# A change to a kernel

A Trainium2 kernel in raw Bass. Each change is traced through the code before it is run; then its result is given, and at the end why.

## The inputs

From the reference program:

~~~python
D_MODEL = 1024
BATCH = 1
SEQ = 256
DEPTH = 1
HEAD_DIM = 64
MIX_WIDTH = D_MODEL
ATT_HEADS = 8
GDN_HEADS = 8
ATT_WIDTH = ATT_HEADS * HEAD_DIM
GDN_WIDTH = GDN_HEADS * HEAD_DIM
MOBA_BLOCK = 256
MOBA_TOPK = 3
MOBA_QCHUNK = 32
GDN_CHUNK = 64
CONV_WIDTH = 4
D_FF = 4 * D_MODEL
REL_BUCKETS = 32
REL_MAX_EXACT = 16
REL_MAX_DIST = 128
EPS = 1e-6
IN_SIZES = [ATT_WIDTH, ATT_WIDTH, ATT_WIDTH, 3 * GDN_WIDTH, GDN_WIDTH, GDN_HEADS, GDN_HEADS]
IN_COLS = sum(IN_SIZES)
CONV_WIDTH_2 = D_MODEL
CONV_K = 3
RET_HEADS = 4
RET_QK_DIM = D_MODEL // RET_HEADS
RET_V_DIM = 2 * RET_QK_DIM
RET_QK = RET_HEADS * RET_QK_DIM
RET_V = RET_HEADS * RET_V_DIM
CHUNK = 128
ROPE_BASE = 10000.0
D_FF_2 = -(-8 * D_MODEL // (3 * 256)) * 256
IN_SIZES_2 = (CONV_WIDTH_2, CONV_WIDTH_2, CONV_WIDTH_2, RET_QK, RET_QK, RET_V, RET_V, D_MODEL, D_MODEL)
N_IN = sum(IN_SIZES_2)
_drawn_inputs = setup_inputs
def setup_inputs(seed=0):
    out = dict(first_inputs(seed))
    for name, value in second_inputs(seed + 1).items():
        if name != "x":
            out[name + "_2"] = value
    return out
def setup_inputs(seed=0):
    import zlib
    import numpy as np
    out = dict(_drawn_inputs(seed))
    spreads = {}
    factors = {'g_ret_2': 6.306, 'g_ffn_2': 3.732}
    for name, (base, spread) in spreads.items():
        noise = np.random.default_rng([zlib.crc32(name.encode()), seed]).standard_normal(out[name].shape)
        drawn = base * np.exp(spread * noise) if base else spread * noise
        out[name] = __import__('jax').numpy.asarray(drawn.astype(out[name].dtype))
    for name, factor in factors.items():
        out[name] = (out[name] * factor).astype(out[name].dtype)
    return out
~~~

## The kernel

This version passes the check below. Parts that the changes do not touch are left out, as marked.

~~~python
import math
from contextlib import ExitStack
import numpy as np
import concourse.bass as bass
from concourse import mybir
F32 = mybir.dt.float32
FR = mybir.dt.float32r
ALU = mybir.AluOpType
ACT = mybir.ActivationFunctionType
AXX = mybir.AxisListType.X
EPS = 1e-6
S = 256
D = 1024
RR = 3
HR = 4
AHEAD = 2
U = 2048
NEG = -1e30
def buckets():
    d = np.arange(256)
# ... lines 21 to 26 stand in the diff
    i = np.arange(128)[:, None]
    j = np.arange(128)[None, :]
    low = (i // (2 * s) == j // (2 * s)) & (i // s % 2 == 1) & (j // s % 2 == 0)
    return (low | (i == j)).astype(np.float32)
# ... lines 31 to 102 left out
PLAN = plan()
# ... lines 104 to 109 left out
NSM = _at
class Line:
    def __init__(self, sem):
        self.sem, self.at, self.strict = sem, {}, False
    def begin(self, e):
        self.e, self.n, self.met, self.arrivals = e, 0, {}, {}
    def tick(self, *names):
        self.n += 1
        for name in names:
            self.at[name] = self.n
        return 1
    def mark(self, name):
        self.at[name] = self.n
    def wait_ge(self, by, name):
        value = by.at[name] if self.strict else by.at.get(name, 1)
        if value and self.met.get(by, 0) < value:
            self.met[by] = value
            self.e.wait_ge(by.sem, value)
    def wait_dma(self, sem, value=16):
        if self.arrivals.get(sem, 0) < value:
            self.arrivals[sem] = value
            self.e.wait_ge(sem, value)
# ... lines 132 to 138 left out
def rep(a, m):
    return a.unsqueeze(1).broadcast_to([128, m, a.shape[1]])
# ... lines 141 to 144 left out
def halves(a):
    return a.rearrange("p (a s) -> p a s", a=2)
# ... lines 147 to 158 left out
def memory(nc, top):
    M = Memory()
    def sb(stack, name, shape, dt=F32):
        return stack.enter_context(nc.sbuf_tensor("t_" + name, shape, dt))
    M.banks = top.enter_context(nc.psum_tensor("banks", [128, 8, 512], F32))
    M.bank = [M.banks[:, i, :] for i in range(8)]
    M.raw = sb(top, "raw", [128, RR, U])
    M.wh = sb(top, "wh", [128, HR, U], FR)
    M.wl = sb(top, "wl", [128, HR, U], FR)
    M.hx = sb(top, "hx", [128, 8, 2, S], FR)
    M.hh, M.hl = M.hx[:, :, 0, :], M.hx[:, :, 1, :]
    M.x = sb(top, "x", [128, 2, D])
    M.xt = sb(top, "xt", [128, 2, D])
    M.ident = sb(top, "ident", [128, 128])
    M.small = sb(top, "small", [128, 256])
    st = M.st = sb(top, "st", [128, 128])
    M.half = sb(top, "half", [128, 128])
    hold = sb(top, "hold", [128, 2048])
    M.wbc = hold[:, 0:1024]
    M.rest = M.wbc.rearrange("p (i n) -> p i n", i=2)
    M.junk, M.junk2 = hold[:, 1024:1536], hold[:, 1536:2048]
    M.ms, M.mp, M.part, M.xpart = st[:, 0:2], st[:, 2:4], st[:, 4:8], st[:, 8:12]
    M.lg, M.sp = st[:, 16:24], st[:, 24:32]
    M.mv, M.rs = st[:, 40:44].rearrange("p (n w) -> p n w", w=2), st[:, 44:46]
    with ExitStack() as p1:
        cin = M.cin = sb(p1, "cin", [128, 12, S + 3])
        cout = M.cout = sb(p1, "cout", [128, 12, S])
        tm = M.tm = sb(p1, "tm", [128, 2, 1536])
        kb = M.kb = sb(p1, "kb", [128, 2, 512])
        M.dU = sb(p1, "dU", [128, 16, 128])
# ... lines 189 to 197 stand in the diff
        M.nearby = M.xt[:].rearrange("p t (s n) -> p (t s) n", n=128)
        M.XT = M.xt[:, 0, :].rearrange("p (s n) -> p s n", n=64)
        fold = tab[:, 7:10, :].rearrange("p a n -> p (a n)")
        M.levels = [fold[:, 64 * l:64 * l + 64] for l in range(len(LEVELS))]
        M.same64, M.eye64 = fold[:, 192:256], fold[:, 256:320]
        M.kT = cout1[:, 0:1024].rearrange("p (j s) -> p j s", j=4)
        M.kq = cout1[:, 1024:3072].rearrange("p (j c w n) -> p j c w n", j=4, c=2, w=2)
        M.kd = tm[:, 0, 0:512]
        M.triu, M.nstrict, M.ones, M.near, M.same, delta, M.cap = (tab[:, i, :] for i in range(7))
        M.delta = delta[:, 0:BASE]
        M.ab = M.dU[:, 0:2, :].rearrange("p a n -> p (a n)")
        M.sa, M.eb = (gs[:, i:i + 16].rearrange("p (c h) -> p c h", c=2) for i in (0, 16))
        M.sa1, M.eb1, M.sn = gs[:, 0:16], gs[:, 16:32], gs[:, 32:48]
        M.ea, M.beta, M.graw, M.gcum = gs[:, 48:56], gs[:, 56:72], gs[:, 72:88], gs[:, 88:104]
        M.eg, M.kdx, M.rn, M.so = gs[:, 104:120], gs[:, 120:136], gs[:, 136:168], gs[:, 176:192]
        M.ab_ = M.ng8[:, 0:128].rearrange("p (s i) -> p s i", i=BASE)
        M.xc = M.ng8[:, 128:256].rearrange("p (s i) -> p s i", i=BASE)
        M.pr = M.ng8[:, 256:384].rearrange("p (s i) -> p s i", i=BASE)
        M.co = M.sq[:, 1024:2048]
        M.Ug = [heads(kb[:, g, :]) for g in range(2)]
        M.zt = cout1[:, 0:1024].rearrange("p (c n) -> p c n", c=2)
        M.vn, M.S1 = tm[:, 1, 0:512], tm[:, 1, 512:768]
        M.o_all = M.sq[:, 0:1024].rearrange("p (c n) -> p c n", c=2)
        M.qs, M.r1 = M.sq[:, 1024:1536], M.sq[:, 1536:2048]
        M.osq = kb[:].rearrange("p c n -> p (c n)")
        with ExitStack() as pa:
            M.qT = sb(pa, "qT", [128, 4, S])
            M.kTa = sb(pa, "kTa", [128, 4, S])
            M.va = sb(pa, "va", [128, 2, 512])
            M.P = sb(pa, "P", [128, 2, 384])
            M.PT = sb(pa, "PT", [128, 2, 384])
            M.T = sb(pa, "T", [128, 2, 384])
# ... lines 230 to 235 left out
        M.up = sb(p2, "up", [128, 2, 512])
        M.tail = sb(p2, "tail", [128, 2, 512])
        M.rl = sb(p2, "rl", [128, 2, 512])
        M.sqb = sb(p2, "sqb", [128, 2, 512])
        M.mh = sb(p2, "mh", [128, 6, S], FR)
        M.ml = sb(p2, "ml", [128, 6, S], FR)
    with ExitStack() as p3:
        M.ya = sb(p3, "ya", [128, 2, D])
        M.Dm = sb(p3, "Dm", [128, 4, 512])
        M.vv = sb(p3, "vv", [128, 2, 512])
# ... lines 246 to 253 left out
            M.rope = sb(pc, "rope", [128, 2, S])
            M.ra = sb(pc, "ra", [128, 2, 2, 512])
            M.dist = M.ra[:, 0, :, :]
        M.gt = sb(p3, "gt", [128, 4, S])
        M.rt = sb(p3, "rt", [128, 2, 512])
        M.ry = sb(p3, "ry", [128, 4, S])
        M.rh = sb(p3, "rh", [128, 4, S], FR)
        M.rlo = sb(p3, "rlo", [128, 4, S], FR)
        M.sg = sb(p3, "sg", [128, 2, 2, 512])
        M.gh = sb(p3, "gh", [128, 8, S], FR)
        M.gl_ = sb(p3, "gl_", [128, 8, S], FR)
        M.bn = sb(p3, "bn", [128, 2, 8])
    with ExitStack() as p4:
        M.gl = sb(p4, "gl", [128, 2, 512])
        M.gsum = sb(p4, "gsum", [128, 2, 512])
        M.usum = sb(p4, "usum", [128, 2, 512])
        M.gtail = sb(p4, "gtail", [128, 2, 512])
        M.utail = sb(p4, "utail", [128, 2, 512])
        M.fh = sb(p4, "fh", [128, 4, S], FR)
        M.fl = sb(p4, "fl", [128, 4, S], FR)
    return M
def build(nc, A, out):
    with ExitStack() as top:
        M = memory(nc, top)
        PE, AC, DV, PO = (Line(top.enter_context(nc.semaphore(n + "_done"))) for n in ("pe", "act", "dve", "pool"))
# ... lines 279 to 285 stand in the diff
        bank, st, gs, tab, ident = M.bank, M.st, M.gs, M.tab, M.ident
        acc = [[0, 1], [2, 3]]
        TAPS = [("tap", a, 3) for a in range(8)]
        def par(name):
            a, w = SM[name]
            return M.small[:, a:a + w]
        def tensor(e):
            q = PE
            q.begin(e)
            free, turn, unit = [None] * 8, [0], [0]
            def take(tile, b=None):
                if b is None:
                    b = 4 + turn[0] % 4
                    turn[0] += 1
                at[tile] = b
                return b
            def opened(b):
                if free[b]:
                    q.wait_ge(*free[b])
            def drain(b, by, name):
                free[b] = (by, name)
            def next_unit():
                i = unit[0]
                unit[0] += 1
                return i
            def all_of(by, name):
                return lambda k: q.wait_ge(by, name)
            def transpose(o, i):
                q.wait_dma(LD["ident"])
                return e.transpose(o, i, ident[:])
            def b_unit(tile, arrived, by, name, kind="B", to=None, mid=None, halved=False):
                b, i = take(tile, to), next_unit()
                assert PLAN[i][0] == kind, (i, PLAN[i], tile)
                h = i % HR
                nt = 1 if kind == "Z" else 2
                q.wait_ge(*((AC, ("hi", i, 0)) if halved else (DV, ("lo", i))))
                opened(b)
                def steps(ks, ns):
                    return [(c, k, n) for k in ks for c in range(nt) for n in ns]
                if halved:
                    order = steps(range(4), (0, 1)) + steps(range(4), (2,)) + steps(range(4, 8), range(3))
                else:
                    order = [(c, k, n) for c in range(nt) for k in range(8) for n in range(3)]
                for n_, (c, k, n) in enumerate(order):
                    if halved and n_ == 8 * nt:
                        q.wait_ge(DV, ("lo", i, 0))
                    elif halved and n_ == 12 * nt:
                        q.wait_ge(DV, ("lo", i))
                    arrived(k)
                    w, a = ((0, 0), (0, 1), (1, 0))[n]
                    if halved:
                        first, last = n_ == 0, n_ == len(order) - 1
                    else:
                        first, last = k == 0 and n == 0, k == 7 and n == 2
                    m = e.matmul(bank[b][:, c * S:c * S + S],
                                 W[w][:, h, k * 128 * nt + c * 128:k * 128 * nt + c * 128 + 128],
                                 H[a][:, k, :], start=first, stop=last, skip_group_check=halved)
                    if n_ == len(order) - 1:
                        m.then_inc(q.sem, q.tick(tile, ("unit", i)))
                    if mid and n_ == 23:
                        mid()
                drain(b, by, name)
# ... lines 348 to 370 left out
                        m.then_inc(q.sem, q.tick(tile, ("unit", i)))
# ... lines 372 to 398 left out
                                m.then_inc(q.sem, q.tick((name, t), *[("unit", i)] * t))
                    if n_ in hooks:
                        hooks[n_]()
            def a_pair(name, act, arrived, ks, outs, hooks={}, ahead=0):
# ... lines 403 to 406 left out
                steps = [(0, kk, n, c) for kk in range(2) for n in range(3) for c in range(2)]
# ... lines 408 to 410 left out
                for t, n_ in order:
                    u, kk, n, c = steps[n_]
# ... lines 413 to 423 left out
                        m.then_inc(q.sem, q.tick((name, t, c), *[("unit", i0 + 1)] * (t * c)))
                    elif kk == 1 and n == 2 and c == 1:
                        m.then_inc(q.sem, q.tick(*[("unit", i0)] * t))
# ... lines 427 to 433 left out
                    drain(outs[t][0], *drains[t])
            def constants(n):
# ... lines 436 to 458 stand in the diff
                assert PLAN[i0][0] == PLAN[i0 + 1][0] == "C"
                for t in range(2):
                    bs = [take(("turn", g, t, 0), 2 * t), take(("turn", g, t, 1), 2 * t + 1),
                          take(("turn", g, t, 2)), take(("turn", g, t, 3))]
                    for p, b in enumerate(bs):
                        opened(b)
                        for k in tiles_of(p):
                            q.wait_ge((DV, AC)[p // 2], ("xn", g, t, p // 2))
                            m = transpose(bank[b][:, place(k)[1]], M.xt[:, t, k * 128:k * 128 + 128])
                        m.then_inc(q.sem, q.tick(("turn", g, t, p)))
                        drain(b, DV, ("xl", g, t, tiles_of(p)[1]))
                    bo = take(("first", g, t))
                    opened(bo)
                    for k in range(8):
                        q.wait_ge(DV, ("lo", i0 + k // 4))
                        for n, (a, w) in enumerate(((0, 0), (0, 1), (1, 0))):
                            q.wait_ge(DV, ("xl", g, t, k))
# ... lines 476 to 478 left out
                            if n == 2 and k == 3:
                                m.then_inc(q.sem, q.tick(*[("unit", i0)] * t))
# ... lines 481 to 497 stand in the diff
                q.wait_ge(AC, "ab")
# ... lines 499 to 504 stand in the diff
                    opened(b)
                    for a in range(4):
# ... lines 507 to 509 left out
                    drain(b, AC, ("sq" if w < 2 else "tm", w, c))
            def queries_and_keys():
# ... lines 512 to 520 stand in the diff
                    q.wait_ge(DV, "graw")
                    e.matmul(bank[b][:, 0:16], M.triu, M.graw, start=True, stop=True)
                    e.matmul(bank[b][:, 16:32], M.ones, M.graw, start=True, stop=True).then_inc(q.sem, q.tick("sums"))
                    drain(b, DV, "kdx0")
# ... lines 525 to 544 left out
                    m.then_inc(q.sem, q.tick(("kT", c, w)))
                    drain(b, AC, ("kT", c, w))
# ... lines 547 to 553 stand in the diff
                    r = slice(64 * w, 64 * w + 64)
                    e.matmul(bank[b][:, 0:128], M.qT[r, p, 0:128], M.kTa[r, p, 0:128], start=True, stop=True)
                for w, b in enumerate(bs):
                    r = slice(64 * w, 64 * w + 64)
                    e.matmul(bank[b][:, 128:384], M.qT[r, p, 128:256], M.kTa[r, p, :], start=True,
                             stop=True).then_inc(q.sem, q.tick(("S", 2 * p + w)))
# ... lines 560 to 581 left out
            for g in range(0, 8, 2):
                bs = [take(("KQ", g + w), None if g < 4 else g + w - 4) for w in range(2)]
# ... lines 584 to 634 left out
                    m.then_inc(q.sem, q.tick(("U", l, g)))
# ... lines 636 to 694 left out
            def after_state():
# ... lines 696 to 713 left out
                for which in range(2):
                    bs = [take(("onto", which, w)) for w in range(2)]
# ... lines 716 to 830 left out
            for h in range(4):
# ... lines 832 to 836 left out
                bs = [take(("rv", h, n), None if h else n) for n in range(2)]
# ... lines 838 to 888 left out
                    m.then_inc(q.sem, q.tick(("turn", "ffn", t, p)))
                    drain(b, DV, ("xl", "ffn", t, tiles_of(p)[1]))
# ... lines 891 to 922 left out
                        m.then_inc(q.sem, q.tick((tile, 0), ("unit", i)))
# ... lines 924 to 939 left out
        def scalar(e):
            q = AC
            q.begin(e)
            done, unit = [0], [0]
            def hi(upto):
                while done[0] < min(upto + 1, len(PLAN)):
# ... lines 946 to 949 left out
                    q.wait_dma(raw_in[r], 16 * (i // RR + 1))
                    if i >= HR:
                        q.wait_ge(PE, ("unit", i - HR))
                    e.copy(M.wh[:, h, 0:n], M.raw[:, r, 0:n]).then_inc(q.sem, q.tick(("hi", i)))
# ... lines 954 to 969 stand in the diff
            q.at["junk"] = 0
            def norm_x(g, t):
                norm_half(g, t, 0)
                norm_half(g, t, 1)
            def norm_half(g, t, c):
                q.wait_ge(DV, ("add", g, t, c))
                square_of(M.x[:, t, cols(c)], M.xpart[:, 2 * t + c:2 * t + c + 1], ("xsq", g, t, c))
            def scale_x(g, t):
# ... lines 978 to 990 stand in the diff
                if k % 4 >= 2:
                    q.wait_ge(DV, ("xl", g, t, k - 2))
                e.activation(M.hh[:, k, t * 128:t * 128 + 128], bank[at["turn", g, t, p]][:, c], ACT.Copy,
                             scale=w[:, k:k + 1]).then_inc(q.sem, q.tick(("xh", g, t, k)))
            def between(g, w, taken, dst):
                def squares(t, c):
                    q.wait_ge(PE, (("mix" if g == "mlp" else "mlp"), t, c))
                    if (t, c) == (1, 1):
                        q.wait_ge(DV, ("m", g, t, c))
                    square_of(bank[2 * t + c][:], M.part[:, 2 * t + c:2 * t + c + 1], ("psq", g, t, c))
# ... lines 1001 to 1013 left out
                for t in range(2):
                    q.wait_ge(PE, ("first", g, t))
                    e.copy(dst[:, t, :], bank[at["first", g, t]][:]).then_inc(q.sem, q.tick(taken(t)))
# ... lines 1017 to 1034 stand in the diff
                o = M.cout[:, 2 * u:2 * u + 2, :]
                e.activation(o, o, ACT.Silu).then_inc(q.sem, q.tick(("silu", u)))
            def token_major(w):
                for c in range(2):
                    b = at["tm", w, c]
                    q.wait_ge(PE, ("tm", w, c))
                    e.copy(M.tm[:, c, w * 512:w * 512 + 512], bank[b][:]).then_inc(q.sem, q.tick(("tm", w, c)))
# ... lines 1042 to 1047 left out
            for u in range(6):
# ... lines 1049 to 1052 left out
                elif u == 0:
                    q.wait_ge(DV, "sn0")
                    e.activation(M.sn, M.sn, ACT.Exp).then_inc(q.sem, q.tick("sn1"))
                    q.wait_ge(DV, "eb")
                    e.activation(M.eb1, M.eb1, ACT.Exp, scale=-1.0).then_inc(q.sem, q.tick("eb1"))
                    q.wait_dma(LD["small"])
# ... lines 1059 to 1084 stand in the diff
                e.activation((M.qT, M.kTa)[u // 2][:, 2 * (u % 2):2 * (u % 2) + 2, :], halves(bank[at["qk", u]][:]),
                             ACT.Copy, scale=(0.125, 1.0)[u // 2]).then_inc(q.sem, q.tick(("qk", u)))
            next_unit()
            token_major(2)
# ... lines 1089 to 1095 stand in the diff
            for c in range(2):
                for w, dst in enumerate((M.kT[:, :, c * 128:c * 128 + 128], M.kq[:, :, c, 0, :], M.kq[:, :, c, 1, :])):
                    q.wait_ge(PE, ("kT", c, w))
                    e.copy(dst, quarters(bank[at["kT", c, w]][:])).then_inc(q.sem, q.tick(("kT", c, w)))
# ... lines 1100 to 1114 left out
            def att_out(p):
                q.wait_ge(PE, ("PV", p))
                q.wait_ge(PE, "w_in read")
                e.copy(M.hh[:, p, :], bank[3][:, 0:256]).then_inc(q.sem, q.tick(("oh", p)))
            for i in range(2):
                q.wait_ge(PE, ("co", i))
                e.copy(M.co[:, i * 512:i * 512 + 512], bank[i][:]).then_inc(q.sem, q.tick(("co", i)))
            next_unit()
            att_exp(0)
# ... lines 1124 to 1130 stand in the diff
            for g in range(2):
                q.wait_ge(PE, ("Xt", g))
                e.copy(M.X[:, 8 * g:8 * g + 8, :], heads(bank[at["Xt", g]][:])).then_inc(q.sem, q.tick(("X", 0, g)))
# ... lines 1134 to 1170 left out
            def gated_norm(c, name):
                q.wait_ge(DV, name)
                e.activation(M.osq[:, c * 512:c * 512 + 512], M.o_all[:, c, :], ACT.Square,
                             scale=0.125).then_inc(q.sem, q.tick(("osq", c)))
# ... lines 1175 to 1355 left out
        def vector(e):
            q = DV
            q.begin(e)
            done, unit = [0], [0]
            def lo(upto):
                while done[0] < min(upto + 1, len(PLAN)):
# ... lines 1362 to 1365 left out
                    q.wait_dma(raw_in[r], 16 * (i // RR + 1))
                    q.wait_ge(AC, ("hi", i))
                    e.tensor_tensor(M.wl[:, h, 0:n], M.raw[:, r, 0:n], M.wh[:, h, 0:n].bitcast(F32),
                                    ALU.subtract).then_inc(q.sem, q.tick(("lo", i)))
            def next_unit():
                lo(unit[0] + AHEAD)
                unit[0] += 1
# ... lines 1373 to 1379 stand in the diff
                                ALU.subtract).then_inc(q.sem, q.tick(("lo", i, p), *[("lo", i)] * p))
            def tt(o, a, b, op, *names):
                return e.tensor_tensor(o, a, b, op).then_inc(q.sem, q.tick(*names))
            def ts(o, a, s1, s2, op0, op1, *names):
                if op1 is None:
                    return e.tensor_scalar(o, a, s1, None, op0).then_inc(q.sem, q.tick(*names))
                return e.tensor_scalar(o, a, s1, s2, op0, op1).then_inc(q.sem, q.tick(*names))
            def stt(o, a, s, b, op0, op1, *names):
                return e.scalar_tensor_tensor(out=o, in0=a, scalar=s, in1=b, op0=op0,
                                              op1=op1).then_inc(q.sem, q.tick(*names))
            def norm_x(g, t):
                q.wait_ge(AC, ("xsq", g, t, 1))
                stt(M.ms[:, t:t + 1], M.xpart[:, 2 * t:2 * t + 1], EPS, M.xpart[:, 2 * t + 1:2 * t + 2], ALU.add,
                    ALU.add, ("ms", g, t))
# ... lines 1394 to 1406 stand in the diff
                    q.wait_ge(AC, ("xh", g, t, k))
                    stt(M.hl[:, k, t * 128:t * 128 + 128], bank[at["turn", g, t, p]][:, c], w[:, k:k + 1],
                        M.hh[:, k, t * 128:t * 128 + 128].bitcast(F32), ALU.mult, ALU.subtract, ("xl", g, t, k))
# ... lines 1410 to 1428 left out
            def between(g, w, arrived):
# ... lines 1430 to 1443 left out
                scale_x(g, 1)
                trailing_of_x(g, 1, range(8), w)
                lo_half(0)
# ... lines 1447 to 1453 stand in the diff
                e.scalar_tensor_tensor(out=M.junk2, in0=M.x[:, t, cols(0)], scalar=1.0 / 1024, in1=M.x[:, t, cols(0)],
                                       op0=ALU.mult, op1=ALU.mult, accum_out=M.xpart[:, 2 * t:2 * t + 1]).then_inc(
# ... lines 1456 to 1477 stand in the diff
                next_unit()
                if u == 0:
# ... lines 1480 to 1489 left out
                elif u == 5:
                    for c in range(2):
                        for w in range(2):
                            q.wait_ge(AC, ("sq", w, c))
                    e.tensor_reduce(M.rn, heads(M.sq), AXX, ALU.add).then_inc(q.sem, q.tick("rn0"))
# ... lines 1495 to 1507 stand in the diff
                    q.wait_ge(q, "gc")
                    tt(M.kdx, bank[b][:, 16:32], M.gcum, ALU.subtract, "kdx0")
                elif u == 3:
# ... lines 1511 to 1914 left out
        def gpsimd(e):
            q = PO
            q.begin(e)
            def tt(o, a, b, op, *names):
                return e.tensor_tensor(o, a, b, op).then_inc(q.sem, q.tick(*names))
# ... lines 1920 to 1922 left out
            def rstd(g, t):
                q.wait_ge(DV, ("ms", g, t))
                root(M.ms[:, t:t + 1], ("rstd", g, t))
            def load_T(h):
                skew, dst = A["skew"], M.Ts[h % 4]
                q.wait_dma(LD["skew"])
                if h >= 4:
                    q.wait_ge(DV, ("P", h - 4))
                e.dma_start(dst[:, 128:384], bass.AP(skew.tensor, h * 128 * 384 + 127,
                                                     [[383, 128], [1, 256]])).then_inc(LD[f"T{h}"], 16)
                e.dma_start(dst[:, 0:128], bass.AP(skew.tensor, h * 128 * 384 + 255,
                                                   [[383, 128], [1, 128]])).then_inc(LD[f"T{h}"], 16)
# ... lines 1935 to 1938 left out
            e.dma_start(M.rb, A["rbT"]).then_inc(LD["rbT"], 16)
            rstd("in", 0)
            rstd("in", 1)
            e.dma_start(tab[:], A["tab"].rearrange("p (a n) -> p a n", n=128)).then_inc(LD["tab"], 16)
            q.wait_ge(DV, "row")
            e.dma_start(A["scr"], M.rrow).then_inc(LD["scr"], 16)
            q.wait_dma(LD["scr"])
# ... lines 1946 to 1951 stand in the diff
                o = heads(M.tm[:, c, 1024:1536])
                q.wait_ge(AC, ("tm", 2, c))
                q.wait_ge(DV, "beta")
                tt(o, o, bc(M.beta[:, 8 * c:8 * c + 8], 64), ALU.mult, ("vb", c))
            for c in range(2):
                z = heads(M.zz[:, c, :])
# ... lines 1958 to 1968 stand in the diff
            e.dma_start(M.wbc, A["post_mix"].partition_broadcast(128)).then_inc(LD["post_mix"], 16)
            for c in range(2):
# ... lines 1971 to 1986 left out
            for h in range(4):
                for w, dst in enumerate((M.qr, M.kr)):
                    va, vb = halves(M.ra[:, w, 0, :]), halves(M.ra[:, w, 1, :])
# ... lines 1990 to 2011 left out
        def sync(e):
# ... lines 2013 to 2015 left out
            def weights(i):
                r = i % RR
                if i >= RR:
# ... lines 2019 to 2028 stand in the diff
                    q.wait_ge(by, ("out", t))
                    e.dma_start(out[t * 128:t * 128 + 128, a], M.xt[:, t, a]).then_inc(s_out, 16)
# ... lines 2031 to 2041 left out
def kernel(**inputs):
# ... lines 2043 to 2045 left out
    W = np.empty((len(PLAN), 128, U), np.float32)
# ... lines 2047 to 2057 left out
    small = np.empty((128, NSM), np.float32)
    def put(name, a):
        small[:, SM[name][0]:SM[name][0] + SM[name][1]] = a
    for name, key in (("pre_mix", "pre_mix_norm"), ("pre_mlp", "pre_mlp_norm"), ("g_mix", "g_mix_2"),
                      ("g_ffn", "g_ffn_2"), ("g_ret", "g_ret_2")):
        put(name, g[key][0].reshape(-1, 128).T)
    put("conv1", g["conv_w"][0].reshape(4, 12, 128).transpose(2, 1, 0).reshape(128, 48))
    put("conv2", g["w_conv_2"][0].reshape(3, 8, 128).transpose(2, 1, 0).reshape(128, 24))
# ... lines 2066 to 2074 stand in the diff
        "post_mlp": np.ascontiguousarray(g["post_mlp_norm"][0]),
        "g_final": np.ascontiguousarray(g["g_final_2"]),
    }
    nc = bacc.Bacc("TRN2", target_bir_lowering=False, num_devices=1)
    A = {n: nc.dram_tensor("in_" + n, a.shape, F32, kind="ExternalInput").ap() for n, a in arrays.items()}
# ... lines 2080 to 2085 left out
~~~

## The check

Each version is built for the chip and then run in the instruction-level simulator with its race detector on. The run must end, and the outputs must be finite and agree with the reference within bounds. A version can fail by a data race, a semaphore race, a deadlock, NaN or inf, wrong values, a read of memory that it has not written, or a refusal by the build. The simulator fills memory that was never written with NaN and refuses most reads of bytes that still belong to an earlier tile. The race detector takes semaphore waits and drains, with what follows from them, as order. Queue order serves between TensorE's matmuls and transposes, except in the row-tile case below; on another engine it does not order a compute instruction's write after an earlier compute instruction's read, whatever the distance. It also counts as data races, when nothing orders them, two engines on one PSUM bank and 32-partition quadrant, reads included; two matmuls from different row tiles of one tiling mode into one bank and quadrant; and two Pool instructions in which different Q7 cores both read or both write the same 16 partitions, the cores being counted from each operand's start partition. A wait on an engine's compute instruction covers its earlier compute instructions. Most reads of SBUF or PSUM bytes last written under another tensor's name are refused, padding included.

## Change 1, to the kernel above

~~~diff
--- before.py
+++ after.py
@@ -21,6 +21,8 @@
     large = 16 + (np.log(np.maximum(d, 1).astype(np.float32) / np.float32(16))
                   / np.float32(math.log(128 / 16)) * np.float32(16)).astype(np.int32)
     return np.where(d < 16, d, np.minimum(large, 31))
+SPLIT = 3
+BY_VECTOR = (0, 5)
 BASE = 8
 LEVELS = (8, 16, 32)
 def level_mask(s):
@@ -189,9 +191,11 @@
         M.AT = hold[:].rearrange("p (s n) -> p s n", n=128)
         tab = M.tab = sb(p1, "tab", [128, 10, 128])
         gs = M.gs = sb(p1, "gs", [128, 256])
+        M.rbc = sb(p1, "rbc", [128, S])[:]
         cin1 = cin[:].rearrange("p a b -> p (a b)")
         cout1 = cout[:].rearrange("p a s -> p (a s)")
         M.ng8 = kb[:, 0, 0:384]
+        M.xT = cout1[:, 0:8 + 8 * S]
         M.X = cin1[:, 0:1024].rearrange("p (s n) -> p s n", s=16)
         M.sq = cin1[:, 0:2048]
         M.zz = cin1[:, 2048:3072].rearrange("p (t n) -> p t n", t=2)
@@ -279,7 +283,8 @@
         raw_in = [top.enter_context(nc.semaphore(f"raw_in{i}")) for i in range(RR)]
         LD = {n: top.enter_context(nc.semaphore("in_" + n)) for n in (
             "x0", "x1", "small", "ident", "tab", "onehot", "neg", "rbT", "scr", "skew", "post_mix", "post_mlp",
-            "dist", "rope", "g_final", *(f"T{h}" for h in range(8)))}
+            "dist", "rope", "g_final", "xTa", "xTb", *(f"T{h}" for h in range(8)),
+            *(f"W{i}a" for i in range(SPLIT)))}
         s_out = top.enter_context(nc.semaphore("out_written"))
         at = {}
         H, W = (M.hh, M.hl), (M.wh, M.wl)
@@ -436,23 +441,6 @@
                 q.wait_ge(PO, "half")
                 for i in range(n):
                     e.matmul(bank[3][:, 0:128], M.half[:], M.half[:], start=True, stop=True)
-            def turn_x(g):
-                bs = [take(("turn", g, p)) for p in range(4)]
-                for b in bs:
-                    opened(b)
-                for t in range(2):
-                    for p, b in enumerate(bs):
-                        for kk in range(2):
-                            k = 2 * p + kk
-                            q.wait_ge((DV, AC)[p // 2], ("xn", g, t, p // 2))
-                            m = transpose(bank[b][:, kk * S + t * 128:kk * S + t * 128 + 128],
-                                          M.xt[:, t, k * 128:k * 128 + 128])
-                            if kk == 1 and t == 1:
-                                m.then_inc(q.sem, q.tick(("turn", g, p)))
-                    if t == 0:
-                        constants(4)
-                for p, b in enumerate(bs):
-                    drain(b, DV, ("xl", g, 2 * p + 1))
             def between(g, drains):
                 i0 = next_unit()
                 next_unit()
@@ -481,17 +469,36 @@
                             elif n == 2 and k == 7:
                                 m.then_inc(q.sem, q.tick(("first", g, t), *[("unit", i0 + 1)] * t))
                     drain(bo, *drains[t])
-            constants(14)
-            turn_x("in")
-            b = take("bias", 0)
+            constants(9)
+            x_in = lambda k: q.wait_ge(DV, ("xl", "in", k))
+            b, i = take("ab", 1), next_unit()
             opened(b)
-            q.wait_dma(LD["onehot"])
-            q.wait_dma(LD["rbT"])
-            e.matmul(bank[b][0:8, 0:384], M.rb, M.oh, start=True, stop=True).then_inc(q.sem, q.tick("bias"))
-            drain(b, DV, "row")
-            constants(1)
-            x_in = lambda k: q.wait_ge(DV, ("xl", "in", k))
-            b_unit("ab", x_in, AC, "ab", "Z", to=1, halved=True)
+            steps = [(k, n) for n in range(3) for k in range(4)] + [(k, n) for n in (0, 2, 1) for k in range(4, 8)]
+            for k, n in steps:
+                q.wait_ge(*((DV, ("lo", i, k // 4)) if n == 2 else (AC, ("hi", i, k // 4))))
+                q.wait_ge(*((DV, ("xl", "in", k)) if n == 1 else (AC, ("xh", "in", k))))
+                w, a = ((0, 0), (0, 1), (1, 0))[n]
+                m = e.matmul(bank[b][:, 0:S], W[w][:, i % HR, k * 128:k * 128 + 128], H[a][:, k, :],
+                             start=(k, n) == steps[0], stop=(k, n) == steps[-1])
+            m.then_inc(q.sem, q.tick("ab", ("unit", i)))
+            drain(b, AC, "ab")
+            def bias_row():
+                b = take("bias", 0)
+                opened(b)
+                q.wait_dma(LD["onehot"])
+                q.wait_dma(LD["rbT"])
+                e.matmul(bank[b][0:8, 0:384], M.rb, M.oh, start=True, stop=True).then_inc(q.sem, q.tick("bias"))
+                drain(b, DV, "row")
+            def roots():
+                b = take("roots")
+                opened(b)
+                q.wait_dma(LD["ident"])
+                for t in range(2):
+                    q.wait_ge(PO, ("rstd", "in", t))
+                    m = e.matmul(bank[b][:, t * 128:t * 128 + 128], M.ms[:, t:t + 1].broadcast_to([128, 128]), ident[:],
+                                 start=True, stop=True)
+                m.then_inc(q.sem, q.tick("roots"))
+                drain(b, AC, "rbc")
             def gates():
                 b = take("gates")
                 opened(b)
@@ -499,6 +506,7 @@
                 transpose(bank[b][:, 0:128], M.ab[:, 0:128])
                 transpose(bank[b][:, 128:256], M.ab[:, 128:256]).then_inc(q.sem, q.tick("gates"))
                 drain(b, DV, "eb")
+                bias_row()
             def token_major(w):
                 for c in range(2):
                     b = take(("tm", w, c), 2 * w + c if w < 2 else None)
@@ -512,9 +520,9 @@
                 token_major(0)
                 token_major(1)
             for u in range(6):
-                b_unit(("conv", u), x_in, AC, ("cin", u), halved=u == 0,
-                       mid=gates if u == 0 else queries_and_keys if u == 5 else None)
-                if u == 1:
+                b_unit(("conv", u), x_in, *((DV, ("cin", u)) if u in BY_VECTOR else (AC, ("cq", u))), halved=u < 2,
+                       mid=gates if u == 0 else roots if u == 1 else queries_and_keys if u == 5 else None)
+                if u == 2:
                     b = take("sums")
                     opened(b)
                     q.wait_dma(LD["tab"])
@@ -547,7 +555,7 @@
             b_unit(("qk", 1), x_in, AC, ("qk", 1))
             def att_scores(p):
                 bs = [take(("S", 2 * p + w)) for w in range(2)]
-                q.wait_ge(AC, ("qk", 3))
+                q.wait_ge(PO, ("qs", 2 + p // 2))
                 for b in bs:
                     opened(b)
                 for w, b in enumerate(bs):
@@ -954,16 +962,20 @@
             def next_unit():
                 hi(unit[0] + AHEAD)
                 unit[0] += 1
-            def hi_halves(n=U):
+            def hi_half(p, n=U):
                 i, n = done[0], n // 2
-                done[0] += 1
-                q.wait_dma(raw_in[i % RR], 16 * (i // RR + 1))
+                done[0] += p
+                if i < SPLIT and p == 0:
+                    q.wait_dma(LD[f"W{i}a"])
+                else:
+                    q.wait_dma(raw_in[i % RR], 16 * (i // RR + 1))
                 if i >= HR:
                     q.wait_ge(PE, ("unit", i - HR))
-                for p in range(2):
-                    e.copy(M.wh[:, i % HR, p * n:p * n + n],
-                           M.raw[:, i % RR, p * n:p * n + n]).then_inc(
-                               q.sem, q.tick(("hi", i, p), *[("hi", i)] * p))
+                e.copy(M.wh[:, i % HR, p * n:p * n + n],
+                       M.raw[:, i % RR, p * n:p * n + n]).then_inc(q.sem, q.tick(("hi", i, p), *[("hi", i)] * p))
+            def hi_halves():
+                hi_half(0)
+                hi_half(1)
             def square_of(a, o, name):
                 q.wait_ge(q, "junk")
                 e.activation(M.junk, a, ACT.Square, scale=1.0 / 32, accum_out=o).then_inc(q.sem, q.tick(name, "junk"))
@@ -978,13 +990,6 @@
                 q.wait_ge(PO, ("rstd", g, t))
                 e.activation(M.xt[:, t, cols(1)], M.x[:, t, cols(1)], ACT.Copy,
                              scale=M.ms[:, t:t + 1]).then_inc(q.sem, q.tick(("xn", g, t, 1)))
-            def turn_x(g, w):
-                for k in range(8):
-                    b = at["turn", g, k // 2]
-                    q.wait_dma(LD["small"])
-                    q.wait_ge(PE, ("turn", g, k // 2))
-                    e.activation(M.hh[:, k, :], bank[b][:, k % 2 * S:k % 2 * S + S], ACT.Copy,
-                                 scale=w[:, k:k + 1]).then_inc(q.sem, q.tick(("xh", g, k)))
             def leading_of_x(g, t, k, w):
                 p, c = place(k)
                 q.wait_ge(PE, ("turn", g, t, p))
@@ -1017,18 +1022,29 @@
                     if t == 0:
                         hi(unit[0] + 3)
                         unit[0] += 2
-            e.dma_start(ident[:], A["ident"]).then_inc(LD["ident"], 16)
-            e.dma_start(M.small[:, 0:NSM], A["small"]).then_inc(LD["small"], 16)
+            def leading_of_tokens(*ks):
+                for k in ks:
+                    q.wait_dma(LD["xTa"])
+                    if k >= 4:
+                        q.wait_dma(LD["xTb"])
+                    e.activation(M.hh[:, k, :], M.xT[:, 8 + k * S:8 + k * S + S], ACT.Copy,
+                                 scale=M.xT[:, k:k + 1]).then_inc(q.sem, q.tick(("xh", "in", k)))
+            leading_of_tokens(0, 1)
+            hi_half(0, 1024)
+            leading_of_tokens(2, 3, 4, 5)
+            hi_half(1, 1024)
+            leading_of_tokens(6, 7)
+            hi_halves()
+            q.wait_ge(PE, "ab")
+            e.copy(M.ab, bank[at["ab"]][:, 0:S]).then_inc(q.sem, q.tick("ab"))
+            hi_half(0)
             for t in range(2):
                 q.wait_dma(LD[f"x{t}"])
                 square_of(M.x[:, t, cols(1)], M.xpart[:, 2 * t + 1:2 * t + 2], ("xsq", "in", t, 1))
-                scale_x("in", t)
-            hi_halves(1024)
-            turn_x("in", par("pre_mix"))
-            hi_halves()
-            next_unit()
-            q.wait_ge(PE, "ab")
-            e.copy(M.ab, bank[at["ab"]][:, 0:S]).then_inc(q.sem, q.tick("ab"))
+            hi_half(1)
+            unit[0] += 1
+            q.wait_ge(PE, "roots")
+            e.copy(M.rbc, bank[at["roots"]][:, 0:S]).then_inc(q.sem, q.tick("rbc"))
             cw = par("conv1").rearrange("p (a k) -> p a k", k=4)
             def silu_of(u):
                 q.wait_ge(DV, ("tap", 2 * u + 1, 3))
@@ -1059,26 +1075,31 @@
                     e.activation(M.ea, par("A_log"), ACT.Exp).then_inc(q.sem, q.tick("ea"))
                     q.wait_ge(q, "sn1")
                     e.activation(M.sn, M.sn, ACT.Ln, bias=1.0).then_inc(q.sem, q.tick("sn2"))
-                q.wait_ge(PE, ("conv", u))
-                e.copy(M.cin[:, 2 * u:2 * u + 2, 3:], halves(bank[at["conv", u]][:])).then_inc(
-                    q.sem, q.tick(("cin", u)))
-                q.wait_ge(q, ("cin", u))
+                if u in BY_VECTOR:
+                    by = DV
+                else:
+                    by = PO
+                    q.wait_ge(PE, ("conv", u))
+                    e.copy(M.cin[:, 2 * u:2 * u + 2, 3:], halves(bank[at["conv", u]][:])).then_inc(
+                        q.sem, q.tick(("cq", u)))
+                if u == 2:
+                    q.wait_ge(DV, "gc")
+                    e.activation(M.eg, M.gcum, ACT.Exp).then_inc(q.sem, q.tick("eg"))
+                    q.wait_ge(DV, "kdx0")
+                    e.activation(M.kdx, M.kdx, ACT.Exp).then_inc(q.sem, q.tick("kdx"))
+                elif u > 2:
+                    if u == 3:
+                        silu_of(0)
+                        silu_of(1)
+                    silu_of(u - 1)
+                q.wait_ge(by, ("cin", u))
                 q.wait_ge(PO, "pad")
                 for i in range(2):
                     a = 2 * u + i
                     e.activation(M.cout[:, a, :], M.cin[:, a, 0:S], ACT.Copy,
                                  scale=cw[:, a, 0:1]).then_inc(q.sem, q.tick(("tap", a, 0)))
-                if u == 1:
-                    q.wait_ge(DV, "gc")
-                    e.activation(M.eg, M.gcum, ACT.Exp).then_inc(q.sem, q.tick("eg"))
-                    q.wait_ge(DV, "kdx0")
-                    e.activation(M.kdx, M.kdx, ACT.Exp).then_inc(q.sem, q.tick("kdx"))
-                elif u:
-                    if u == 2:
-                        silu_of(0)
-                    silu_of(u - 1)
-                    if u == 5:
-                        silu_of(5)
+                if u == 5:
+                    silu_of(5)
             def qk(u):
                 next_unit()
                 q.wait_ge(PE, ("qk", u))
@@ -1089,7 +1110,8 @@
             next_unit()
             for c in range(2):
                 q.wait_ge(PE, ("z", c))
-                e.activation(M.zz[:, c, :], bank[at["z", c]][:], ACT.Silu).then_inc(q.sem, q.tick(("zz", c)))
+                q.wait_ge(PO, ("rstd", "in", c))
+                e.activation(M.zz[:, c, :], bank[at["z", c]][:], ACT.Silu, scale=M.ms[:, c:c + 1]).then_inc(q.sem, q.tick(("zz", c)))
             q.wait_ge(DV, ("dU", 3))
             e.activation(M.dU[:], M.dU[:], ACT.Exp).then_inc(q.sem, q.tick("dexp"))
             qk(0)
@@ -1124,7 +1146,8 @@
             att_exp(1)
             for c in range(2):
                 q.wait_ge(PE, ("va", c))
-                e.copy(M.va[:, c, :], bank[at["va", c]][:]).then_inc(q.sem, q.tick(("va", c)))
+                e.activation(M.va[:, c, :], bank[at["va", c]][:], ACT.Copy,
+                             scale=M.ms[:, c:c + 1]).then_inc(q.sem, q.tick(("va", c)))
                 if c == 0:
                     next_unit()
             att_turn(0)
@@ -1373,7 +1396,10 @@
             def lo_half(p, n=U):
                 i, n = done[0], n // 2
                 done[0] += p
-                q.wait_dma(raw_in[i % RR], 16 * (i // RR + 1))
+                if i < SPLIT and p == 0:
+                    q.wait_dma(LD[f"W{i}a"])
+                else:
+                    q.wait_dma(raw_in[i % RR], 16 * (i // RR + 1))
                 q.wait_ge(AC, ("hi", i, p))
                 a = slice(p * n, p * n + n)
                 e.tensor_tensor(M.wl[:, i % HR, a], M.raw[:, i % RR, a], M.wh[:, i % HR, a].bitcast(F32),
@@ -1394,13 +1420,6 @@
             def scale_x(g, t):
                 q.wait_ge(PO, ("rstd", g, t))
                 ts(M.xt[:, t, cols(0)], M.x[:, t, cols(0)], M.ms[:, t:t + 1], None, ALU.mult, None, ("xn", g, t, 0))
-            def turn_x(g, w):
-                for k in range(8):
-                    b = at["turn", g, k // 2]
-                    q.wait_dma(LD["small"])
-                    q.wait_ge(AC, ("xh", g, k // 2 * 2 + 1))
-                    stt(M.hl[:, k, :], bank[b][:, k % 2 * S:k % 2 * S + S], w[:, k:k + 1], M.hh[:, k, :].bitcast(F32),
-                        ALU.mult, ALU.subtract, ("xl", g, k))
             def trailing_of_x(g, t, ks, w):
                 for k in ks:
                     p, c = place(k)
@@ -1447,7 +1466,15 @@
                 lo_half(1)
                 lo(unit[0] + 3)
                 unit[0] += 2
-            for t in range(2):
+            def trailing_of_tokens(*ks):
+                for k in ks:
+                    q.wait_dma(LD["xTa"])
+                    if k >= 4:
+                        q.wait_dma(LD["xTb"])
+                    q.wait_ge(AC, ("xh", "in", k))
+                    stt(M.hl[:, k, :], M.xT[:, 8 + k * S:8 + k * S + S], M.xT[:, k:k + 1], M.hh[:, k, :].bitcast(F32),
+                        ALU.mult, ALU.subtract, ("xl", "in", k))
+            def squares(t):
                 q.wait_dma(LD[f"x{t}"])
                 if t:
                     q.wait_ge(q, ("xsq", "in", 0, 0))
@@ -1456,22 +1483,31 @@
                                            q.sem, q.tick(("xsq", "in", t, 0)))
                 q.wait_ge(q, ("xsq", "in", t, 0))
                 norm_x("in", t)
-                scale_x("in", t)
+            trailing_of_tokens(0, 1)
             lo_half(0, 1024)
+            trailing_of_tokens(2, 3, 4, 5)
             lo_half(1, 1024)
-            turn_x("in", par("pre_mix"))
+            trailing_of_tokens(6, 7)
             lo_half(0)
             lo_half(1)
             q.wait_ge(PE, "bias")
             q.wait_dma(LD["neg"])
             tt(M.rrow, bank[at["bias"]][0:8, 0:384], M.ng, ALU.add, "row")
-            next_unit()
+            lo_half(0)
+            squares(0)
+            squares(1)
+            lo_half(1)
+            unit[0] += 1
             cw = par("conv1").rearrange("p (a k) -> p a k", k=4)
             rq, rk = (M.rn.rearrange("p (c w h) -> p c w h", c=2, w=2)[:, :, w, :] for w in range(2))
             q.wait_ge(PE, "gates")
+            q.wait_dma(LD["small"])
             pv = halves(bank[at["gates"]][:, 0:256])
-            tt(M.sa, pv[:, :, 112:120], rep(par("dt_bias"), 2), ALU.add, "sa")
-            e.tensor_copy(M.eb, pv[:, :, 120:128]).then_inc(q.sem, q.tick("eb"))
+            for c in range(2):
+                q.wait_ge(PO, ("rstd", "in", c))
+                stt(M.sa[:, c, :], pv[:, c, 112:120], M.ms[:, c:c + 1], par("dt_bias"), ALU.mult, ALU.add, "sa")
+            for c in range(2):
+                ts(M.eb[:, c, :], pv[:, c, 120:128], M.ms[:, c:c + 1], None, ALU.mult, None, "eb")
             q.wait_ge(q, "sa")
             stt(M.sn, M.sa1, -1.0, M.sa1, ALU.mult, ALU.min, "sn0")
             for u in range(6):
@@ -1495,13 +1531,17 @@
                     q.wait_ge(q, "rn0")
                     ts(rq, rq, EPS, 64.0, ALU.add, ALU.mult, "rn1")
                     ts(rk, rk, EPS, None, ALU.add, None, "rn1")
+                if u in BY_VECTOR:
+                    q.wait_ge(PE, ("conv", u))
+                    q.wait_ge(AC, "rbc")
+                    tt(M.cin[:, 2 * u:2 * u + 2, 3:], halves(bank[at["conv", u]][:]), rep(M.rbc, 2), ALU.mult, ("cin", u))
                 for k in range(1, 4):
                     for i in range(2):
                         a = 2 * u + i
                         q.wait_ge(AC if k == 1 else q, ("tap", a, k - 1))
                         stt(M.cout[:, a, :], M.cin[:, a, k:k + S], cw[:, a, k:k + 1], M.cout[:, a, :], ALU.mult,
                             ALU.add, ("tap", a, k))
-                if u == 1:
+                if u == 2:
                     q.wait_ge(PE, "sums")
                     b = at["sums"]
                     e.tensor_copy(M.gcum, bank[b][:, 0:16]).then_inc(q.sem, q.tick("gc"))
@@ -1946,6 +1986,16 @@
             e.dma_start(A["skew"], bass.AP(A["scr"].tensor, 0, [[384, 8], [0, 128], [1, 384]])).then_inc(LD["skew"], 16)
             load_T(0)
             load_T(1)
+            for u in range(6):
+                if u not in BY_VECTOR:
+                    o = M.cin[:, 2 * u:2 * u + 2, 3:]
+                    q.wait_ge(AC, ("cq", u))
+                    q.wait_ge(AC, "rbc")
+                    tt(o, o, rep(M.rbc, 2), ALU.mult, ("cin", u))
+            def scaled(u):
+                o = (M.qT, M.kTa)[u // 2][:, 2 * (u % 2):2 * (u % 2) + 2, :]
+                q.wait_ge(AC, ("qk", u))
+                tt(o, o, rep(M.rbc, 2), ALU.mult, ("qs", u))
             q.wait_ge(DV, "rn1")
             root(M.rn, "rn")
             for c in range(2):
@@ -1958,11 +2008,17 @@
                 q.wait_ge(AC, ("zz", c))
                 q.wait_dma(LD["small"])
                 tt(z, z, rep(par("gdn_w"), 8), ALU.mult, ("zw", c))
+            scaled(0)
             q.wait_ge(AC, ("kT", 1, 2))
             q.wait_ge(AC, "kdx")
             tt(heads(M.kd), heads(M.tm[:, 0, 512:1024]), bc(M.kdx[:, 0:8], 64), ALU.mult, "kd")
+            scaled(1)
+            scaled(2)
             q.wait_ge(DV, "ab_")
-            for h in range(2, 8):
+            load_T(2)
+            load_T(3)
+            scaled(3)
+            for h in range(4, 8):
                 load_T(h)
             for by in (PE, AC, DV):
                 q.wait_ge(by, "attention")
@@ -2019,10 +2075,24 @@
                     q.wait_ge(DV, ("lo", i - RR))
                 n = 1024 if PLAN[i][0] == "Z" else U
                 e.dma_start(M.raw[:, r, 0:n], A["W"][i, :, 0:n]).then_inc(raw_in[r], 16)
+            def half_of(i, p):
+                n = (1024 if PLAN[i][0] == "Z" else U) // 2
+                e.dma_start(M.raw[:, i, p * n:p * n + n], A["W"][i, :, p * n:p * n + n]).then_inc(
+                    raw_in[i] if p else LD[f"W{i}a"], 16)
+            a = 8 + 4 * S
+            e.dma_start(M.xT[:, 0:a], A["xT"][:, 0:a]).then_inc(LD["xTa"], 16)
+            half_of(0, 0)
+            e.dma_start(M.xT[:, a:a + 4 * S], A["xT"][:, a:a + 4 * S]).then_inc(LD["xTb"], 16)
+            half_of(0, 1)
+            half_of(1, 0)
+            half_of(1, 1)
+            e.dma_start(ident[:], A["ident"]).then_inc(LD["ident"], 16)
+            e.dma_start(M.small[:, 0:NSM], A["small"]).then_inc(LD["small"], 16)
+            half_of(2, 0)
             for t in range(2):
                 e.dma_start(M.x[:, t, :], A["x"][t * 128:t * 128 + 128, :]).then_inc(LD[f"x{t}"], 16)
-            weights(0)
-            for i in range(1, len(PLAN)):
+            half_of(2, 1)
+            for i in range(SPLIT, len(PLAN)):
                 weights(i)
             for t in range(2):
                 for by, a in ((AC, slice(0, 384)), (DV, slice(384, 1024))):
@@ -2066,9 +2136,11 @@
     for name, key in (("A_log", "A_log"), ("dt_bias", "dt_bias"), ("dec_f", "dec_f_2"), ("dec_b", "dec_b_2"),
                       ("gdn_w", "gdn_norm_w")):
         put(name, np.broadcast_to(g[key][0], (128, SM[name][1])))
+    xT = g["x"][0].T.reshape(8, 128, S).transpose(1, 0, 2).reshape(128, 8 * S)
+    xT = np.concatenate([g["pre_mix_norm"][0].reshape(8, 128).T, xT], 1)
     onehot, neg = table_onehot()
     arrays = {
-        "W": W, "x": np.ascontiguousarray(g["x"][0]), "small": small, "ident": np.eye(128, dtype=np.float32),
+        "W": W, "x": np.ascontiguousarray(g["x"][0]), "xT": np.ascontiguousarray(xT), "small": small, "ident": np.eye(128, dtype=np.float32),
         "tab": table_gdn(), "onehot": onehot, "neg": neg, "rbT": np.ascontiguousarray(g["rel_bias"].T),
         "dist": table_dist(), "rope": table_rope(),
         "post_mix": np.ascontiguousarray(g["post_mix_norm"][0]),
~~~

### Trace

1. Hunks in order.
 - Constants `SPLIT = 3`, `BY_VECTOR = (0, 5)`.
 - Memory: new `rbc` [128, 256] F32; `M.xT = cout1[:, 0:2056]`, an alias of `cout`.
 - New DMA semaphores `xTa`, `xTb`, `W0a..W2a`.
 - TensorE: `turn_x` removed; "ab" hand-unrolled into bank 1; `bias_row` moved inside `gates`; `roots` added; `sums` moved to u == 2; conv drains split; `att_scores` waits PO `("qs", ...)`.
 - ScalarE: `hi_half`, `leading_of_tokens`, new start order, `rbc` copy; conv loop reordered; `zz` and `va` scaled by `M.ms`.
 - VectorE: `lo_half` on `W{i}a`, `trailing_of_tokens`, `squares`, scaled `sa`/`eb`; `cin` for u 0 and 5; `gc` moved to u == 2.
 - GpSimd: in-place `cin` scaling for u 1 to 4, `scaled(u)` for qT/kTa, `load_T` regrouped.
 - Sync: `half_of` loads, `xT` loads. Host: array `xT`.

2. Layout of `xT`. The host builds 8 weight columns, then 8 planes of 256, which is 2056 of the 3072 columns of `cout1`. The first DMA carries 0:1032 (weights and k 0..3), the second 1032:2056 (k 4..7). `leading_of_tokens` and `trailing_of_tokens` wait `xTa`, and also `xTb` for k >= 4. Every read follows its arrival.

3. Does tap 0 of u = 0 overwrite `xT` too early? ScalarE first does `q.wait_ge(by, ("cin", 0))` with `by = DV`. That VectorE instruction comes after all `xl` reads, each of which waited on ScalarE's `xh`. Both engines' reads precede the write; the line closes it.

4. Split weights. Unit 0 has n = 1024, so halves of 512 columns: k 0..3 and 4..7. `hi_half(0, 1024)` waits `W0a` at 16 and leaves `done` at 0; `hi_half(1, 1024)` waits `raw_in[0]` at 16 and sets `done` to 1. Unit 3 reuses slot 0 and expects 32: one increment from `half_of(0, 1)`, one from `weights(3)`, which waits DV `("lo", 0)`. The counts agree.

5. The "ab" unit. It makes 12 steps over k 0..3, then 12 over k 4..7, starting at (0, 0) and stopping at (7, 1). n = 2 waits `("lo", 0, k // 4)`, otherwise `("hi", 0, k // 4)`; n = 1 waits `xl`, otherwise `xh`. Each product has both operands written.

6. Start-up cycle? VectorE waits "bias" before `squares`. TensorE issues "bias" in the mid hook of conv 0 (n_ = 23), needing "ab" from ScalarE and `lo` of unit 1 half 0, both earlier on their queues. `roots` in conv 1 waits PO `rstd`, which needs `ms`, which needs ScalarE `xsq`. Before that hook conv 1 needs `("hi", 2, 0)` and `("lo", 2, 0)`, issued on ScalarE and VectorE ahead of their squares. ScalarE reaches `wait_ge(PE, "roots")` after both of its `xsq`. No cycle here. The DMA lines for `onehot` and `neg` are left out.

7. `roots` value and operands. Stationary `M.ms[:, t:t+1].broadcast_to([128, 128])` against `ident` gives out[m, n] = ms[n], so each row of `rbc` holds the token factors. Both operands are F32 in SBUF and the output is PSUM. The copy into `rbc` is by ScalarE, from PSUM. A step of 0 in the stationary operand has no stated prohibition in the Trainium skill, but it does not say outright that it is allowed.

8. Conv loop, u = 0. ScalarE emits `sn1`, `eb1`, `ea`, `sn2`, then waits DV `("cin", 0)`. VectorE emits `cin` 0 once conv 0 and `rbc` are done. ScalarE then emits taps (0, 0) and (1, 0), and VectorE runs k = 1..3. VectorE's u == 0 lines are partly left out; what they could need on ScalarE appears to come before that wait.

9. u = 1. ScalarE copies `("cq", 1)`, GpSimd scales in place and ticks `("cin", 1)`, ScalarE waits PO and writes tap 0, and VectorE follows. GpSimd reaches this loop after "row", the `skew` DMA and `load_T(1)`, none of which needs conv 1. It proceeds.

10. u = 2, the reordered trip: does `gc` arrive before ScalarE needs it? ScalarE's order is now `("cq", 2)`, then
 `if u == 2: q.wait_ge(DV, "gc")`, `eg`, `q.wait_ge(DV, "kdx0")`, `kdx`, and only after that
 `q.wait_ge(by, ("cin", u))`, followed by the activations ticking `("tap", 4, 0)` and `("tap", 5, 0)`.

11. VectorE at u = 2. u = 2 is not in `BY_VECTOR`, so it goes into the taps: for k = 1, a = 4, `q.wait_ge(AC if k == 1 else q, ("tap", a, k - 1))` waits for ScalarE's `("tap", 4, 0)`. Only after this whole loop stands `if u == 2: q.wait_ge(PE, "sums")` and the `tensor_copy` that ticks "gc".

12. The cycle: ScalarE's tap (4, 0) stands behind its wait on "gc"; VectorE's "gc" stands behind its wait on tap (4, 0). Could `wait_ge` drop one as already met? `met` holds only values already waited for. "gc" is ticked once, after the u = 2 taps, so its value exceeds any earlier DV wait of ScalarE's; tap (4, 0) has an AC tick later than "rbc", tap (3, 0) or `("hi", 5)`, the latest that VectorE has waited for. Neither wait can be dropped. Could another engine tick either semaphore? Each `Line` has its own semaphore, incremented by its own instructions. The old code had the `gc` wait after the tap activations of u = 1, which left VectorE free; the new order removes that.

13. Does TensorE's `sums` matter? It is issued after conv 2 and waits `graw` and `tab`; it can complete, but VectorE never reaches the copy that reads it.

14. Remaining places, briefly. `att_scores(p)` waits `("qs", 2 + p // 2)`: `qs` 2 covers `qs` 0, and `qs` 3 covers `qs` 1, since a wait on a compute instruction covers earlier compute instructions of that engine. `va` is scaled by `M.ms` after `zz` waited on both `rstd`. The two `sa` writes touch disjoint columns and the wait takes the last tick. At u = 5, VectorE waits `sq` before `cin` 5; the printed `elif u == 0` suggests ScalarE's squares sit ahead, but those lines are left out.

15. Weighing. As far as the lines are printed, accesses before u = 2 are ordered by their waits, and no refused operand was found. The mutual wait between ScalarE on "gc" and VectorE on `("tap", 4, 0)` holds on every schedule, because both queues are in order. The forecast is that the run stops at conv unit 2 with ScalarE and VectorE waiting on each other.

Verdict before the run: it deadlocks (chance of passing: 3 in 100).

### Result

The version deadlocked.

~~~text
DeadlockException: Deadlock detected!
simulate(): machine quiescent with 30 timeline(s) still parked — deadlock:
  core 0 I-1642: parked on SemWait { wait: SyncWait { sync_type: semaphore, id: 101, ant_name: Some("act_done"), wait_mode: sem_ge_imm, wait_value: Some(34), wait_reg: None }, receive_overhead_ns: 7 }
  core 0 I-3426: parked on SemWait { wait: SyncWait { sync_type: semaphore, id: 102, ant_name: Some("dve_done"), wait_mode: sem_ge_imm, wait_value: Some(53), wait_reg: None }, receive_overhead_ns: 12 }
  core 0 I-381: parked on SemWait { wait: SyncWait { sync_type: semaphore, id: 101, ant_name: Some("act_done"), wait_mode: sem_ge_imm, wait_value: Some(37), wait_reg: None }, receive_overhead_ns: 35 }
[cut]
~~~

## Trying a fix

Step 12 found this cycle. The wait for `act_done` 34 is likely VectorE's for `("tap", 4, 0)`; that for `dve_done` 53 is for `("lo", 6)`, which VectorE issues after "gc"; 37 is likely GpSimd's for `("cq", 3)`. ScalarE must issue both u = 2 taps before `eg` and `kdx`.

~~~diff
--- before.py
+++ after.py
@@ -1083,10 +1083,5 @@
                     e.copy(M.cin[:, 2 * u:2 * u + 2, 3:], halves(bank[at["conv", u]][:])).then_inc(
                         q.sem, q.tick(("cq", u)))
-                if u == 2:
-                    q.wait_ge(DV, "gc")
-                    e.activation(M.eg, M.gcum, ACT.Exp).then_inc(q.sem, q.tick("eg"))
-                    q.wait_ge(DV, "kdx0")
-                    e.activation(M.kdx, M.kdx, ACT.Exp).then_inc(q.sem, q.tick("kdx"))
-                elif u > 2:
+                if u > 2:
                     if u == 3:
                         silu_of(0)
@@ -1099,5 +1094,10 @@
                     e.activation(M.cout[:, a, :], M.cin[:, a, 0:S], ACT.Copy,
                                  scale=cw[:, a, 0:1]).then_inc(q.sem, q.tick(("tap", a, 0)))
-                if u == 5:
+                if u == 2:
+                    q.wait_ge(DV, "gc")
+                    e.activation(M.eg, M.gcum, ACT.Exp).then_inc(q.sem, q.tick("eg"))
+                    q.wait_ge(DV, "kdx0")
+                    e.activation(M.kdx, M.kdx, ACT.Exp).then_inc(q.sem, q.tick("kdx"))
+                elif u == 5:
                     silu_of(5)
             def qk(u):
~~~

ScalarE now issues taps 4 and 5 before waiting for "gc", so VectorE can finish unit 2 and copy `sums`. TensorE issues `sums` without needing `eg` or `kdx`. The silu waits at u > 2 name taps of earlier units and stay satisfiable. Tick numbers are derived from the moved order. The remaining risk is a fault in the later attention code, or in left-out lines at u = 3 or 5, that the deadlock hid. Chance of passing: 82 in 100.

The patched version passed the check.

The run confirms that moving the block cures the deadlock, and it exposed no later fault; the patched version was not run on a chip. No wait is added, but `eg` and `kdx` lose their place ahead of the wait for `("cin", 2)`. One forecast sentence is too wide: at u = 5, `silu_of(5)` waits for `("tap", 11, 3)` of its own unit, safely after that unit's tap 0 activations.

## Why change 1 failed

Two in-order queues deadlock when each holds, behind a wait, the increment that the other waits for. The rule follows from the code and queue order. Before the change, the u == 1 trip issued its tap activations ahead of the "gc" wait. The Trainium skill's page on debugging hangs lists an unsatisfiable set of semaphore waits as a cause, so a chip would hang too (not run).

The trace in hindsight. The forecast was right. Steps 10 to 12 decided it: the order on ScalarE, the order on VectorE, and the check that `met` drops neither wait.

Step 8 rested on left-out VectorE lines of the `u == 0` branch, and step 14 on left-out ScalarE lines for the squares. Step 6 left the `onehot` and `neg` loads unseen. Step 7 left open the zero step of `M.ms[:, t:t+1].broadcast_to([128, 128])` as a stationary operand.

The patched version keeps all of those lines unchanged and passes, which settles these doubts for the check; it settles nothing about a chip.

To carry over. When a change moves a wait on another engine ahead of instructions in the same queue, check whether the awaited tick stands, directly or through further engines, behind a wait for one of the instructions now pushed back.
